# A change to a kernel

A Trainium2 kernel in raw Bass. Each change is traced through the code before it is run; then its result is given, and at the end why.

## The inputs

From the reference program:

~~~python
D_MODEL = 1024
BATCH = 1
SEQ = 512
DEPTH = 1
HEAD_DIM = 64
MIX_WIDTH = D_MODEL
ATTN_WIDTH = MIX_WIDTH // 2
FOURIER_WIDTH = MIX_WIDTH - ATTN_WIDTH
N_FOURIER_GROUPS = FOURIER_WIDTH // HEAD_DIM
N_Q_HEADS = ATTN_WIDTH // HEAD_DIM
Q_PER_KV = 4
N_KV_HEADS = N_Q_HEADS // Q_PER_KV
KV_WIDTH = N_KV_HEADS * HEAD_DIM
IN_PROJ_WIDTH = FOURIER_WIDTH + ATTN_WIDTH + 2 * KV_WIDTH
WINDOW = 128
BLOCK = 128
N_BUCKETS = 32
MAX_DISTANCE = 128
N_EXPERTS = 16
CAPACITY_FACTOR = 2
D_EXPERT = 1024
N_ADA = 6
EPS = 1e-6
DEPTH_2 = 2
BLOCK_Q = 128
NORM_EPS = 1e-6
MLA_HEADS = 8
MLA_Q_RANK = 256
MLA_KV_RANK = 128
MLA_NOPE = 64
MLA_ROPE = 32
MLA_V = 64
ROPE_BASE = 10000.0
DIFF_HEADS = 4
DIFF_QK = 64
DIFF_V = 2 * DIFF_QK
DIL_CONFIGS = ((128, 1), (512, 4), (2048, 16))
DIL_GROUPS = len(DIL_CONFIGS)
DIL_HEADS_PER_GROUP = 4
SB_HEADS = 4
D_FF = 2816
CONV_WIDTH = 3
EVEN_IN = sum(EVEN_SPLITS)
EVEN_OUT = MLA_HEADS * MLA_V + DIFF_HEADS * DIFF_V
SB_QKV = SB_HEADS * HEAD_DIM
def setup_inputs(seed=0):
    out = dict(first_inputs(seed))
    for name, value in second_inputs(seed + 1).items():
        if name != "x":
            out[name + "_2"] = value
    return out
def setup_inputs(seed=0):
    import zlib
    import numpy as np
    out = dict(_drawn_inputs(seed))
    spreads = {}
    factors = {'norm_mix_g': 8.0,
     'norm_ffn_g': 5.161,
     'b_fourier': 2.827,
     'q_norm_g': 8.0,
     'k_norm_g': 8.0,
     'sink': 8.0,
     'ev_cq_g_2': 6.716,
     'ev_ckv_g_2': 3.635,
     'ev_lam_k2_2': 34.176,
     'ffn_conv_b_2': 16.749,
     'ev_lam_q1_2': 8.0,
     'ev_lam_k1_2': 8.0,
     'ev_lam_q2_2': 5.296,
     'ev_subln_g_2': 8.0,
     'ev_post_g_2': 6.221,
     'od_pre_g_2': 5.303,
     'od_post_g_2': 6.708,
     'ffn_pre_g_2': 3.275,
     'ffn_post_g_2': 4.685}
    for name, (base, spread) in spreads.items():
        noise = np.random.default_rng([zlib.crc32(name.encode()), seed]).standard_normal(out[name].shape)
        drawn = base * np.exp(spread * noise) if base else spread * noise
        out[name] = __import__('jax').numpy.asarray(drawn.astype(out[name].dtype))
    for name, factor in factors.items():
        out[name] = (out[name] * factor).astype(out[name].dtype)
    return out
~~~

## The kernel

This version passes the check below. Parts that the changes do not touch are left out, as marked.

~~~python
import math
from contextlib import ExitStack
import numpy as np
import concourse.bass as bass
from concourse import mybir
F32 = mybir.dt.float32
F32R = mybir.dt.float32r
ALU = mybir.AluOpType
ACT = mybir.ActivationFunctionType
AX_X = mybir.AxisListType.X
P = 128
S = 512
TT = S // P
D = 1024
DT = D // P
HD = 64
# ... lines 17 to 22 left out
N_EXP, CAP, D_EXP = 16, 64, 1024
# ... lines 24 to 29 left out
SB_H = 4
D_FF = 2816
FT = D_FF // P
HALF = S // 2
# ... lines 34 to 36 left out
SLAB = 2048
# ... lines 38 to 49 left out
    at = {}
    for g, group in enumerate(VEC_GROUPS):
# ... lines 52 to 107 left out
    at, w = {}, 0
    for name, v in table.items():
        at[name] = (w, v.shape[1])
# ... lines 111 to 118 left out
def build(nc, t, out, CONST_AT):
    VEC = vec_columns()
    with ExitStack() as ctx:
# ... lines 122 to 124 left out
        def sem(name):
            if name not in sems:
                sems[name] = ctx.enter_context(nc.semaphore(name))
            return sems[name]
        def alias(name, shape, before=0, dtype=F32R):
# ... lines 130 to 144 left out
        xT = sb("xT", [P, DT, S])
        h_high = alias("h_high", [P, DT, S])
        hT = sb("hT", [P, DT, S])
# ... lines 148 to 158 left out
        SQ = 3
# ... lines 160 to 162 left out
        square = sb("square", [P, SQ, S])
        root = sb("root", [P, S])
        ff_split1 = alias("ff_split1", [P, 2, S])
        rstd = sb("rstd", [P, 2, S])
        normed = rstd
        WORK = 19616
        LOW_OD, LOW_FF = 2 * 6 * S + TT * 12 * HD + 4 * S + TT * SB_H * HD, (FT + 8) * S
        low_od, low_ff = (alias(f"low_{n}", [P, DT, S], at) for n, at in (("od", LOW_OD), ("ff", LOW_FF)))
# ... lines 171 to 188 left out
        bank = [ctx.enter_context(nc.psum_tensor(f"bank{i}", [P, S], F32)) for i in range(8)]
        SKEW = BIAS_W + 1
        bias_dram = nc.dram_tensor("bias_rows", (N_HEADS, P, SKEW), F32, kind="Internal").ap()
        def cst(name):
            a, w = CONST_AT[name]
            if a >= FRONT:
                a += SB_CONST - FRONT
            return const[:, a:a + w]
# ... lines 197 to 200 left out
        ident, ones, head_ones = cst("ident"), cst("ones"), cst("head_ones")
        rel, causal = cst("rel"), cst("causal")
        ymix = hT
        def col(name, i=0):
            return vec[:, VEC[name] + i:VEC[name] + i + 1]
        class Area:
            def __init__(self, at=0):
                self.at = at
            def take(self, *shape):
                n = int(np.prod(shape))
                v = work[:, self.at:self.at + n]
                self.at += n
                assert self.at <= WORK, self.at
                if len(shape) == 1:
                    return v
                names = "abcd"[:len(shape)]
                return v.rearrange(f"p ({' '.join(names)}) -> p {' '.join(names)}",
                                   **{x: s for x, s in zip(names, shape)})
        eps_col = small[:, 0:1]
        silu_0 = vec[:, (len(VEC_GROUPS) - 1) * P + 16:(len(VEC_GROUPS) - 1) * P + 16 + 3 * DT].rearrange("p (k r) -> p k r", r=3)
        at = (len(VEC_GROUPS) - 1) * P + 16 + 3 * DT
# ... lines 222 to 229 left out
        inverse_col = small[:, 65:65 + TT]
        sqrt_col = small[:, 70:70 + TT]
# ... lines 232 to 304 left out
        out_even = Area(5 * SLAB).take(DT, S)
# ... lines 306 to 398 left out
        def plan_cols(w, c0, n, used, count):
            kt = w.shape[0] // P
            v = viewed(kt * n, lambda x: x.rearrange("p (k n) -> p k n", k=kt))
            g = plan([(v, w[:, c0:c0 + n].rearrange("(k p) n -> p k n", p=P))], used, count)
            return g, v
# ... lines 404 to 410 left out
        split_slabs = []
# ... lines 412 to 450 left out
        def ready_pe(pe, g):
            if g in split_slabs:
                pe.wait_ge(sem("split_low"), split_slabs.index(g) + 1)
            else:
                loaded(pe, g)
        def split_act(act, n):
            g = split_slabs[n]
            loaded(act, g)
            if high_before[n] is not None:
                act.wait_ge(*high_before[n])
            words = shape_of[g][0]
            act.activation(high_of(n, words), slab_view(g)[:, 0:words], ACT.Copy).then_inc(sem("split_high"), 1)
        def highs(n):
            return n + 1 - (len(od_out) if n > OUT3_SPLIT else 0)
        def split_dve(dve, n):
            g = split_slabs[n]
            dve.wait_ge(sem("split_high"), highs(n))
            words = shape_of[g][0]
            dve.tensor_tensor(ring_low[:, slot_of(g), 0:words], slab_view(g)[:, 0:words], high_of(n, words).bitcast(F32),
                              ALU.subtract).then_inc(sem("split_low"), 1)
# ... lines 471 to 475 left out
               .then_inc(sem("split_high") if part else sem("out_half"), 1)
# ... lines 477 to 487 left out
                dve.wait_ge(sem("split_high"), base + i + 1)
# ... lines 489 to 493 left out
                o.then_inc(sem("split_low"), 1)
# ... lines 495 to 502 left out
                o.then_inc(sem("split_high"), 1)
# ... lines 504 to 511 left out
            dve.tensor_tensor(h_high[:, k, :], ymix[:, k, :], y_high1[:, k, :].bitcast(F32), ALU.subtract).then_inc(sem("out_low"), 1)
# ... lines 513 to 516 left out
            dve.tensor_tensor(h_high[:, k, :], ymix[:, k, :], y_high2[:, k, :].bitcast(F32), ALU.subtract).then_inc(sem("out_low"), 1)
# ... lines 518 to 521 left out
            dve.tensor_tensor(y_odd_low[k], y_odd[k], y_high2[:, k, :].bitcast(F32), ALU.subtract).then_inc(sem("out_low"), 1)
# ... lines 523 to 583 left out
        ev_cq = plan_cols(ew, 0, 256, sem("evin_done"), 2)
        ev_kv = plan_cols(ew, 256, 160, sem("evin_done"), 4)
        ev_dq = [plan_cols(ew, 416 + 256 * j, 256, sem("evin_done"), 4 + 2 * (j + 1)) for j in range(2)]
# ... lines 587 to 593 left out
        ev_dk = [plan_cols(ew, 928 + 256 * j, 256, sem("evin_done"), 8 + 2 * (j + 1)) for j in range(2)]
        wkv = t["ev_w_ukv_2"][0].rearrange("p (h c) -> p h c", h=MLA_H)
        v = slab_view(len(slabs))[:, 0:2 * MLA_H * NOPE].rearrange("p (r n) -> p r n", r=2)
# ... lines 597 to 603 stand in the diff
            for j in range(FT):
                v = viewed(SLAB, lambda x: x.rearrange("p (k b c) -> p k b c", k=DT, b=2))
                pieces = [(v[:, :, b, :], wu[:, D_FF * b + P * j:D_FF * b + P * j + P]
                           .rearrange("(k p) n -> p k n", p=P)) for b in range(2)]
                up.append((plan(pieces, sem("up_done"), 2 * FT * i + 2 * (j + 1)), v))
            for j in range(FT // 2):
                down.append(plan_rows(wd, 2 * j, 2, sem("down_used"), FT * i + 2 * (j + 1)))
            return up, down
        ffn_w = [plan_ffn(0)]
        ow = t["od_w_in_2"][0]
        od_sqk = [plan_cols(ow, 2304 + 256 * j, 256, sem("odin_done"), 2 * (j + 1)) for j in range(2)]
        od_sv = plan_cols(ow, 2816, 256, sem("odin_done"), 4 + TT)
        od_qk = [plan_cols(ow, 256 * j, 256, sem("odin_done"), 8 + 2 * (j + 1)) for j in range(6)]
        od_v = [plan_cols(ow, 1536 + 256 * j, 256, sem("odin_done"), 20 + TT * (j + 1)) for j in range(3)]
        od_out = [plan_cols(t["od_w_out_2"][0], 512 * j, 512, sem("out3_done"), 4 * (j + 1)) for j in range(2)]
        ffn_w.append(plan_ffn(1))
        IN_SPLIT = split(in_u + in_q + [in_kv], first=[(sem("ada_used"), EARLY - 1 + i) for i in range(2)])
        OUT1_SPLIT = split(out1_w)
        EV_SPLIT = split([ev_cq, ev_kv] + ev_dq + ev_dk + ev_dv, third=2, first=[(sem("moe_used"), n) for n in high_free])
        OUT2_SPLIT = split_into(ev_out, (3, 4, 5, 2))
        UP_SPLIT, DOWN_SPLIT = [0, 0], [0, 0]
        UP_SPLIT[0], DOWN_SPLIT[0] = split(ffn_w[0][0], third=2), split(ffn_w[0][1])
# ... lines 626 to 628 left out
        UP_SPLIT[1], DOWN_SPLIT[1] = split(ffn_w[1][0], third=2), split(ffn_w[1][1])
# ... lines 630 to 688 left out
        class Attention:
# ... lines 690 to 725 left out
            def last(self, kind):
# ... lines 727 to 737 left out
        def attention_pe(pe, att, after_scores=None, before_last=None, steps=None):
# ... lines 739 to 773 left out
            def values(u):
                o = bank[att.out_banks[u % len(att.out_banks)]]
                pe.wait_ge(*att.copied(u))
                if u >= len(att.out_banks):
                    pe.wait_ge(*att.out(u - len(att.out_banks)))
                if u >= 2 and units[u - 2].kind == "minus":
                    sub_sum(pe, u - 2 - MLA_UNITS)
                if units[u].kind == "late":
                    pe.wait_ge(sem("att_probs"), 2 * (u0 + u + 1))
                    for r in range(2):
                        pe.matmul(o[HD * r:HD * r + HD, P:2 * P], st_rec[:, u % 4, r:r + 1].to_broadcast([P, HD]), ident,
                                  start=True, stop=True)
                vals = units[u].vals
                for j, pair in enumerate(vals):
                    for r, v in enumerate(pair):
                        m = v.shape[-1]
                        mm = pe.matmul(o[m * r:m * r + m, 0:P], v, att.pt[u % 2][r][:, P * j:P * j + P], start=(j == 0),
                                       stop=(j == len(vals) - 1))
                mm.then_inc(sem("att_pv"), 1)
# ... lines 793 to 816 left out
        def attention_act(act, att, before_unit=None):
            units, s = att.units, att.s
            n, u0 = len(units), att.first
            def exponents(u):
# ... lines 821 to 824 left out
                for r in range(2):
                    row = s[:, u % att.bufs, r, 0:w]
                    src, scale = row, 1.0
                    if att.pe_bias:
                        src, scale = bank[att.score_banks(u)[r]][:, 0:w], att.scale_of(u)
# ... lines 830 to 865 left out
        def attention_dve(dve, mark, att, before_unit=None, steps=None):
# ... lines 867 to 870 left out
            for step in steps or range(n + att.mult_after):
# ... lines 872 to 874 left out
                if step < n:
                    x, b = units[u], u % att.bufs
                    scale = att.scale_of(u)
# ... lines 878 to 915 left out
                if step < n:
                    seen(max_there)
                    dve.tensor_scalar(st_neg[:, u % 4, :], st_max[:, u % 4, :], -scale if att.pe_bias else -1.0, None, ALU.mult).then_inc(sem("att_max"), 1)
                if 0 <= v < n and units[v].kind != "late":
# ... lines 920 to 922 left out
                    if x.kind == "minus":
                        d = v - MLA_UNITS
                        seen(mark(dve.scalar_tensor_tensor(rec[:, 1:2], rec[:, 1:2], neg_lam, den_sub[:, d:d + 1], ALU.mult, ALU.mult)))
                        dve.scalar_tensor_tensor(p0, p1, rec[:, 1:2], p0, ALU.mult, ALU.add).then_inc(sem("att_probs"), 2)
                    else:
                        for r, p in enumerate((p0, p1)):
# ... lines 929 to 933 left out
        DOWN_ORDER = [6, 7, 0, 1, 2, 3, 4, 5]
        NORMS = [("mix", 0, 0, 8), ("qk", 5, 5, 5), ("c", 3, 2, 2)]
        BEFORE = {x[0]: tuple(sum(y[c] for y in NORMS[:i]) for c in range(1, 4)) for i, x in enumerate(NORMS)}
# ... lines 937 to 950 stand in the diff
            (at,) = [e for e, steps in WIDE_STEPS.items() if what in steps[name]]
            steps = WIDE_STEPS[at]
            return sem(at), sum(len(steps[n]) for n in WIDE[:WIDE.index(name)]) + steps[name].index(what) + 1
# ... lines 954 to 956 left out
        def route_step(name):
            (at,) = [e for e, steps in ROUTE_STEPS.items() if name in steps]
            return sem(at), ROUTE_STEPS[at].index(name) + 1
# ... lines 960 to 967 stand in the diff
                act.wait_ge(sem("norm_summed"), BEFORE[name][0] + i - SQ + 1)
            act.activation(square[:, i % SQ, :], norms[n][0][j], ACT.Square).then_inc(sem("norm_squared"), 1)
        def rms_root(act, name, norms, n):
            act.wait_ge(sem("norm_summed"), BEFORE[name][0] + sum(len(x[0]) for x in norms[:n + 1]))
            if n >= 2:
                act.wait_ge(*scaled(name, n - 1))
            act.activation(rstd[:, n % 2, :], bank[6 + n % 2][:, :], ACT.Sqrt, scale=norms[n][2], bias=eps_col)\
               .then_inc(sem("norm_root"), 1)
        def rms_sum(pe, name, norms, n):
            s0, n0, _ = BEFORE[name]
            srcs, m, _ = norms[n]
# ... lines 979 to 981 left out
            for j in range(len(srcs)):
                pe.wait_ge(sem("norm_squared"), s0 + i + j + 1)
                pe.matmul(bank[6 + n % 2][:, :], m, square[:, (i + j) % SQ, :], start=(j == 0), stop=(j == len(srcs) - 1))\
                  .then_inc(sem("norm_summed"), 1)
        def rms_dve(dve, name, n, scale_tiles):
            n0 = BEFORE[name][1]
            dve.wait_ge(sem("norm_root"), n0 + n + 1)
            dve.reciprocal(rstd[:, n % 2, :], rstd[:, n % 2, :]).then_inc(sem("norm_inverse"), 1)
            dve.wait_ge(sem("norm_inverse"), n0 + n + 1)
# ... lines 991 to 1063 stand in the diff
            for k in range(DT + behind):
                if k < len(between):
                    split_act(act, between[k])
                if k < DT:
                    act.wait_ge(*ready(k))
                    act.activation(h_high[:, k, :], xT[:, k, :], ACT.Copy, scale=gain(k)).then_inc(sem("x_gained"), 1)
                if k >= behind:
                    wide_square(act, name, k - behind, xT[:, k - behind, :])
            wide_part(act, name)
            wide_root(act, name)
            split_act(act, third)
            wide_keep(act, name)
        def low_x_dve(dve, name, low, gain, between=()):
            for k in range(DT):
                if k < len(between):
                    split_dve(dve, between[k])
                if k == DT - 2:
                    wide_inverse(dve, name)
                dve.wait_ge(*gained(name, k + 1))
                dve.scalar_tensor_tensor(low[:, k, :], xT[:, k, :], gain(k), h_high[:, k, :].bitcast(F32), ALU.mult, ALU.subtract)\
                   .then_inc(sem("x_low"), 1)
        def start_late_pe(pe, step, name, tiles, early, sums):
            def norm_part(at):
                for what in sums.get(at, ()):
                    if what == "first":
                        wide_sum(pe, name, range(4))
                    if what == "second":
                        wide_sum(pe, name, range(4, DT))
                    if what == "sums":
                        token_sums(pe, name, False)
                    if what == "spread":
                        wide_spread(pe, name)
            for k in range(DT):
                pe.wait_ge(*gained(name, k + 1))
                for i, (g, st, mv, m, w) in enumerate(tiles):
                    if k == 0:
                        pe.wait_ge(sem("split_high"), highs(split_slabs.index(g)))
                    pe.matmul(bank[i][0:m, 0:w], st[3 * k], mv[3 * k], start=(k == 0), stop=False)
                for i, (g, st, mv, m, w) in enumerate(tiles[0:early]):
                    if k == 0:
                        ready_pe(pe, g)
# ... lines 1105 to 1111 stand in the diff
                    for p in range(3 * k + 1 + (i < early), 3 * k + 3):
                        mm = pe.matmul(bank[i][0:m, 0:w], st[p], mv[p], start=False, stop=(p == 3 * DT - 1))
                    if k == DT - 1:
                        mm.then_inc(sem(f"{step}_done"), 1)
                norm_part(DT + k)
        def late_out_dve(dve, step, i, o, m, w, tile=None, scale=1.0):
            dve.wait_ge(sem(f"{step}_done"), i + 1)
            src = bank[i % 4][0:m, 0:w]
            if tile is None:
# ... lines 1121 to 1123 left out
            e.then_inc(sem(f"{step}_copied"), 1)
        def out_norm_act(act, step, name, o, after=None):
            if step != "out2":
                root_table(act)
            for k in range(DT):
                act.wait_ge(sem(f"{step}_done"), k + 1)
                wide_square(act, name, k, bank[k % 4][:, :])
                copy_out(act, step, k, 4, o[:, k, :], P, S)
                if after:
                    after(k)
                if k == DT - 2:
                    wide_part(act, name)
            wide_root(act, name)
# ... lines 1137 to 1140 left out
        def project_pe(pe, name, banks, tiles, ready=None, within=None, after=None, started=0, skip=0):
            for i, (g, st, mv, m, w) in enumerate(tiles):
                if i < skip:
                    continue
                ready_pe(pe, g)
                if i >= len(banks):
                    pe.wait_ge(sem(f"{name}_copied"), i - len(banks) + 1)
                for kt in range(started if i < len(banks) else 0, len(st)):
                    if ready and i == 0:
                        pe.wait_ge(*ready(kt))
                    mm = pe.matmul(bank[banks[i % len(banks)]][0:m, 0:w], st[kt], mv[kt], start=(kt == 0),
                                   stop=(kt == len(st) - 1))
                    if within and i == len(tiles) - 1 and 2 * (kt + 1) == len(st):
                        within()
                mm.then_inc(sem(f"{name}_done"), 1)
                if after:
                    after(i)
        def start_pe(pe, banks, tiles, kts, after=None, begun=0):
            for i, b in enumerate(banks):
                g, st, mv, m, w = tiles[i]
# ... lines 1161 to 1165 left out
        def features(gv, src, c0, n=P):
            g, v = gv
            kt = v.shape[1]
            return (g, [v[:, k, c0:c0 + n] for k in range(kt)], [src[:, k, :] for k in range(kt)], n, S)
        def tokens(gv, src, i, c0, n):
            g, v = gv
            kt = v.shape[1]
# ... lines 1173 to 1175 left out
        def split_features(g, low, pick, kt=DT, y=h_high):
# ... lines 1177 to 1179 left out
        def split_columns(gv, low, c0, n=P):
# ... lines 1181 to 1186 left out
        def copy_out(eng, name, i, nb, o, m, w, scale=1.0):
            eng.wait_ge(sem(f"{name}_done"), i + 1)
            src = bank[i % nb][0:m, 0:w]
# ... lines 1190 to 1236 left out
        def sb_after_pe(pe, h):
            pe.wait_ge(sem("sb_low"), h + 1)
            for later in SB_AFTER:
                kt = later[0]
# ... lines 1241 to 1277 left out
        def sb_strict_dve(dve, v):
            strict = cst("strict").unsqueeze(1).to_broadcast([P, 2, P])
            early = v[:, 0:2 * S].rearrange("p (a b) -> p a b", b=S)[:, :, 0:P]
# ... lines 1281 to 1329 left out
        def _(sp):
            sp.dma_start(const[:, 0:FIRST], t["const"][:, 0:FIRST]).then_inc(sem("const_loaded"), 16)
            def load(g):
                pieces, _, _ = slabs[g]
                for h in (g, g + 1) if MOE_0 <= g < MOE_0 + MOE_N else (g,):
                    if before_in_slot[h] is not None:
                        _, used, count = slabs[before_in_slot[h]]
# ... lines 1337 to 1379 left out
        def _(pool):
# ... lines 1381 to 1407 left out
        def _(pe):
# ... lines 1409 to 1463 left out
                    pe.wait_ge(sem("split_high"), IN_SPLIT + 1)
                for i, (_, st, mv, m, w) in enumerate(begun):
                    pe.matmul(bank[i][0:m, 0:w], st[3 * k], mv[3 * k], start=(k == 0), stop=False)
            pe.wait_ge(sem("split_low"), IN_SPLIT + 1)
# ... lines 1468 to 1530 left out
                pe.wait_ge(sem("split_high"), OUT1_SPLIT + m // 2 + 1)
# ... lines 1532 to 1538 left out
                        pe.wait_ge(sem("out_low"), k + 1)
                    pe.matmul(bank[m % 4][:, :], w_hi[:, k, :], h_high[:, k, :], start=False, stop=False)
                pe.wait_ge(sem("split_low"), OUT1_SPLIT + m // 2 + 1)
# ... lines 1542 to 1611 left out
            def gate_up_pe(i, e, w):
# ... lines 1613 to 1615 left out
                up = w // 2 % 2
# ... lines 1617 to 1753 left out
            pe.wait_ge(*EVEN_A.out(EVEN_A.last("late")))
            out2_tiles = [split_features(g, h_high, lambda v, k, c=c: v[:, k, P * c:P * c + P], y=y_high2) for g, _ in ev_out for c in range(2)]
            def sub_norm(i):
# ... lines 1757 to 1759 left out
                if i == 1:
                    pe.wait_ge(sem("sub_dve"), 2)
                    for v in range(16):
                        i = DIFF_ORDER[v % TT]
                        mm = pe.matmul(bank[4 + v // TT][:, P * i:P * i + P], inv_sub[:, v:v + 1].to_broadcast([P, P]),
                                       ident, start=True, stop=True)
                        if v % TT == TT - 1:
# ... lines 1767 to 1785 stand in the diff
                    ready_pe(pe, g)
                    if n >= 6:
                        pe.wait_ge(sem("up_scaled"), 2 * FT * i + n - 5)
                    for k in range(len(st)):
                        mm = pe.matmul(bank[n % 6][:, :], st[k], mv[k], start=(k == 0), stop=(k == len(st) - 1))
                    mm.then_inc(sem("up_done"), 1)
                pe.wait_ge(sem("up_scaled"), 2 * FT * i + 2 * FT)
                for j, (g, _) in enumerate(down):
# ... lines 1794 to 1840 left out
                    pe.wait_ge(sem("out_low"), 2 * DT + 2)
# ... lines 1842 to 1845 left out
            pe.wait_ge(sem("out_low"), 2 * DT + 3)
            start_pe(pe, [0, 1, 2, 3], out3_tiles, 9, begun=4)
            project_pe(pe, "out3", [0, 1, 2, 3], out3_tiles, started=9, ready=lambda k: (sem("out_low"), 2 * DT + 4), within=lambda: wide_sum(pe, "odpost", range(4, 7)),
                       after=lambda i: wide_sum(pe, "odpost", range(4)) if i == 4 else None)
# ... lines 1850 to 1876 left out
        def _(act):
# ... lines 1878 to 1881 left out
            def copy_vec(g):
                n = sum(x[1] for x in VEC_GROUPS[g])
                act.wait_ge(sem("vec_turned"), len(VEC_GROUPS) if g else 1)
                src = bank[6][:, P * (g - 1):P * (g - 1) + n] if g else bank[1][:, 0:n]
# ... lines 1886 to 1998 left out
            def gathered_act(i, j):
                act.wait_ge(sem("x_turned_e"), 2 * i + j + 1)
                for k in range(4 * j, 4 * j + 4):
                    act.activation(x_in[:, k, :], bank[X_BANK[j]][:, P * (k % 4):P * (k % 4) + P], ACT.Identity,
                                   scale=pair_gain[:, k:k + 1], bias=pair_shift[:, k:k + 1]).then_inc(sem("xin_copied"), 1)
# ... lines 2004 to 2068 left out
            for n in range(TT):
                act.wait_ge(sem("mlak_done"), TT + n + 1)
                act.activation(v_mla[:, n, :], bank[4 + n][:, :], ACT.Copy).then_inc(sem("mlak_copied"), 1)
# ... lines 2072 to 2082 left out
            act.wait_ge(*EVEN_A.out(EVEN_A.last("minus")))
            root_table(act)
            act.wait_ge(sem("sub_dve"), 1)
            act.activation(var_sub, var_sub, ACT.Sqrt).then_inc(sem("sub_root"), 1)
# ... lines 2087 to 2101 stand in the diff
                        split_act(act, UP_SPLIT[i] + j + 2)
                    for b in range(2):
                        f = FT * b + j
                        n = 2 * j + b
# ... lines 2106 to 2108 left out
                        act.activation(conv[:, j % 2, b, :], u_ff[:, j % 2, b, :], ACT.Identity,
                                       scale=vec[:, cw + 88 + f:cw + 89 + f], bias=vec[:, cb + f:cb + f + 1])\
# ... lines 2111 to 2161 left out
        def _(dve):
# ... lines 2163 to 2279 left out
            src = aff_T[0:N_EXP, :]
            for r in range(CAP // 8):
# ... lines 2282 to 2284 left out
                src = dst
# ... lines 2286 to 2414 left out
            dve.reciprocal(inv_sub, var_sub).then_inc(sem("sub_dve"), 1)
# ... lines 2416 to 2418 left out
                dve.scalar_tensor_tensor(y, y, subln_g, bank[4 + h][:, :], ALU.mult, ALU.mult).then_inc(sem("sub_dve"), 1)
            for k in range(4, DT):
                dve.wait_ge(sem("sub_dve"), 2 + k - 3)
# ... lines 2422 to 2430 stand in the diff
                for j in range(FT):
                    for b in range(2):
                        f = FT * b + j
                        n = 2 * j + b
                        dve.wait_ge(sem("up_done"), 2 * FT * i + n + 1)
                        dve.tensor_tensor(u_ff[:, j % 2, b, :], bank[n % 6][:, :], root[:, :], ALU.mult)\
# ... lines 2437 to 2442 left out
                    for b in range(2):
# ... lines 2444 to 2448 left out
                        link(dve.scalar_tensor_tensor(y[:, 1:S], u[:, 0:S - 1], vec[:, cw + 44 + f:cw + 45 + f], y[:, 1:S],
                                                      ALU.mult, ALU.add))
                        dve.scalar_tensor_tensor(y[:, 2:S], u[:, 0:S - 2], vec[:, cw + f:cw + f + 1], y[:, 2:S],
                                                 ALU.mult, ALU.add).then_inc(sem("up_conv"), 1)
                    dve.wait_ge(sem("up_silu"), FT * i + j + 1)
                    dve.wait_ge(sem("up_conv"), 2 * FT * i + 2 * j + 2)
                    dve.tensor_tensor(ff[:, j, :], conv[:, j % 2, 0, :], conv[:, j % 2, 1, :], ALU.mult)\
                       .then_inc(sem("up_act"), 1)
# ... lines 2457 to 2463 stand in the diff
                    add_normed_dve(dve, "fpost0", out_ff, lambda k: col("ffn_post_g_2", k))
            dve.wait_ge(*added("evpost"))
            ffn_dve(0)
            dve.wait_ge(*added("fpost0"))
            split_dve(dve, OD_SPLIT + 1)
            low_x_dve(dve, "odpre", low_od, lambda k: col("od_pre_g_2", k))
            split_dve(dve, OD_SPLIT + 2)
            dve.wait_ge(*wide_step("odpre", "kept"))
# ... lines 2472 to 2476 left out
            for i, (o, m, w) in enumerate(odin_out):
                if i == 4:
                    dve.wait_ge(*inverted("odpre"))
# ... lines 2480 to 2536 left out
~~~

## The check

Each version is built for the chip and then run in the instruction-level simulator with its race detector on. The run must end, and the outputs must be finite and agree with the reference within bounds. A version can fail by a data race, a semaphore race, a deadlock, NaN or inf, wrong values, a read of memory that it has not written, or a refusal by the build. The simulator fills memory that was never written with NaN and refuses most reads of bytes that still belong to an earlier tile.

## Change 1, to the kernel above

~~~diff
--- before.py
+++ after.py
@@ -597,7 +597,7 @@
         ev_ukv = (plan([(v[:, r, :].rearrange("p (h c) -> p h c", h=MLA_H), wkv[:, :, NOPE * r:NOPE * r + NOPE]) for r in range(2)],
                        sem("mlak_done"), 2 * TT), v)
         ev_dv = [plan_cols(ew, 1440 + 256 * j, 256, sem("evin_done"), 12 + TT * (j + 1)) for j in range(2)]
-        ev_out = [plan_cols(t["ev_w_out_2"][0], 256 * j, 256, sem("out2_done"), 2 * (j + 1)) for j in range(4)]
+        ev_out = [plan_cols(t["ev_w_out_2"][0], 256 * j, 256, sem("out2_done"), 8 * (j // 2) + 4 + 2 * (j % 2 + 1)) for j in range(4)]
         def plan_ffn(i):
             up, down = [], []
             wu, wd = t["ffn_w_up_2"][i], t["ffn_w_down_2"][i]
@@ -937,14 +937,34 @@
         WIDE = ["mix", "ffn", "evpre", "evpost", "fpre0", "fpost0", "odpre", "odpost", "fpre1", "fpost1"]
         LATE = ["evpre", "fpre0", "odpre", "fpre1"]
         POST = ["evpost", "fpost0", "odpost"]
-        WIDE_STEPS = {"wide_act": {n: ["part", "root"] + ["kept"] * (n in LATE) for n in WIDE},
-                      "wide_pe": {n: ["first", "second", "sums"] + ["spread"] * (n not in ("ffn", "fpost1")) for n in WIDE}}
+        HALVED = {"evpost": "fpre0"}
+        def parts(name):
+            return (0, 1) if name in HALVED or name in HALVED.values() else (None,)
+        def sum_parts(name):
+            return (0, 1) if name in HALVED else (None,)
+        def at_of(h):
+            return slice(0, S) if h is None else slice(HALF * h, HALF * h + HALF)
+        def tokens_of(h):
+            return range(TT) if h is None else range(2 * h, 2 * h + 2)
+        def of_half(what, h):
+            return what if h is None else f"{what}{h}"
+        def before_of(names, name, of=parts):
+            return sum(len(of(n)) for n in names[:names.index(name)])
+        WIDE_STEPS = {"wide_act": {n: [of_half(x, h) for h in sum_parts(n) for x in ("part", "root")] + ["kept"] * (n in LATE) for n in WIDE},
+                      "wide_pe": {n: [of_half(x, h) for h in sum_parts(n) for x in ["first", "second", "sums"]
+                                      + ["spread"] * (n not in ("ffn", "fpost1"))] for n in WIDE}}
         moe_square = TwoParts(*(Area(TOK_AT + TT * D + 2 * S * i).take(2, S) for i in range(2)), Area(HOT_AT + DT // 2 * S).take(2, S), square[:, 1:3, :])
         post_square = Area(DT * S).take(DT, S)
-        even_square = Area(7 * SLAB).take(DT, S)
+        even_square = ([Area(LOW_FF).take(DT, HALF)[:, k, :] for k in range(DT)]
+                       + [square[:, 1 + k // 2, HALF * (k % 2):HALF * (k % 2) + HALF] for k in range(4)]
+                       + [Area(7 * SLAB).take(4, HALF)[:, k, :] for k in range(4)])
         assert HOT_AT + 6 * S <= MOE_END
-        def squared(name, k):
-            return {"mix": hT, "ffn": moe_square, "evpost": even_square, "fpost0": hT, "fpost1": hT}.get(name, post_square)[:, k, :]
+        def squared(name, k, h=None):
+            if h is not None:
+                return even_square[DT * h + k]
+            return {"mix": hT, "ffn": moe_square, "fpost0": hT, "fpost1": hT}.get(name, post_square)[:, k, :]
+        def squares(name, n, h=None):
+            return sem("wide_squared"), DT * (before_of(WIDE, name, sum_parts) + (h or 0)) + n
         WIDE_PART = square[:, 0, :]
         SUM_BANK, SPREAD_BANK = 6, 7
         def wide_step(name, what):
@@ -960,8 +980,8 @@
         def scaled(name, n=1):
             return sem("norm_scaled"), BEFORE[name][2] + n
         X_TOKEN_BANK, OUT_TOKEN_BANK = ((7, 0), (1, 2)), ((3, 4), (5, 6))
-        def added(name, k=DT):
-            return sem("x_added"), DT * POST.index(name) + k
+        def added(name, k=DT, h=None):
+            return sem("x_added"), DT * (before_of(POST, name) + (len(parts(name)) - 1 if h is None else h)) + k
         def rms_square(act, name, norms, n, j):
             i = sum(len(x[0]) for x in norms[:n]) + j
             if i >= SQ:
@@ -991,73 +1011,113 @@
             for o, x, g in scale_tiles:
                 e = dve.scalar_tensor_tensor(o, x, g, rstd[:, n % 2, :], ALU.mult, ALU.mult)
             e.then_inc(sem("norm_scaled"), 1)
-        def wide_square(act, name, k, x):
-            act.activation(squared(name, k), x, ACT.Square).then_inc(sem("wide_squared"), 1)
-        def wide_part(act, name):
-            act.wait_ge(*wide_step(name, "second"))
-            act.activation(WIDE_PART, bank[SUM_BANK][:, :], ACT.Copy).then_inc(wide_step(name, "part")[0], 1)
-        def wide_root(act, name):
-            act.wait_ge(*wide_step(name, "sums"))
-            act.activation(sqrt_col, bank[SUM_BANK][:, 0:TT], ACT.Sqrt, scale=1.0 / D, bias=eps_col)\
-               .then_inc(wide_step(name, "root")[0], 1)
+        def wide_square(act, name, k, x, h=None):
+            act.activation(squared(name, k, h), x, ACT.Square).then_inc(sem("wide_squared"), 1)
+        def wide_part(act, name, h=None):
+            at = at_of(h)
+            act.wait_ge(*wide_step(name, of_half("second", h)))
+            act.activation(WIDE_PART[:, at], bank[SUM_BANK][:, at], ACT.Copy).then_inc(wide_step(name, of_half("part", h))[0], 1)
+        def wide_root(act, name, h=None):
+            i0, i1 = tokens_of(h)[0], tokens_of(h)[-1] + 1
+            act.wait_ge(*wide_step(name, of_half("sums", h)))
+            act.activation(sqrt_col[:, i0:i1], bank[SUM_BANK][:, i0:i1], ACT.Sqrt, scale=1.0 / D, bias=eps_col)\
+               .then_inc(wide_step(name, of_half("root", h))[0], 1)
         def root_table(act):
             act.activation(idle_col, eps_col, ACT.Sqrt)
         def wide_keep(act, name):
             act.wait_ge(*wide_step(name, "spread"))
             act.activation(root[:, :], bank[SPREAD_BANK][:, :], ACT.Copy).then_inc(wide_step(name, "kept")[0], 1)
-        def wide_sum(pe, name, ks):
-            pe.wait_ge(sem("wide_squared"), DT * WIDE.index(name) + ks[-1] + 1)
+        def wide_sum(pe, name, ks, h=None):
+            pe.wait_ge(*squares(name, ks[-1] + 1, h))
             for k in ks:
                 j = k % 4
-                mm = pe.matmul(bank[SUM_BANK][32 * j:32 * j + 32, :], ones[:, 0:32], squared(name, k), start=(k < 4), stop=True,
+                mm = pe.matmul(bank[SUM_BANK][32 * j:32 * j + 32, at_of(h)], ones[:, 0:32], squared(name, k, h), start=(k < 4), stop=True,
                                skip_group_check=True)
-            mm.then_inc(wide_step(name, "first" if ks[0] == 0 else "second")[0], 1)
+            mm.then_inc(wide_step(name, of_half("first" if ks[0] == 0 else "second", h))[0], 1)
         def keep_busy(pe, b, n, w=S):
             for _ in range(n):
                 pe.matmul(bank[b][:, 0:w], ident, const[:, 0:w], start=True, stop=True)
-        def token_sums(pe, name, last):
-            pe.wait_ge(*wide_step(name, "part"))
-            for i in range(TT):
-                mm = pe.matmul(bank[SUM_BANK][:, i:i + 1], WIDE_PART[:, P * i:P * i + P], cst("group")[:, 0:1], start=(i == 0),
+        def token_sums(pe, name, last, h=None):
+            i0 = tokens_of(h)[0]
+            pe.wait_ge(*wide_step(name, of_half("part", h)))
+            for i in tokens_of(h):
+                mm = pe.matmul(bank[SUM_BANK][:, i:i + 1], WIDE_PART[:, P * i:P * i + P], cst("group")[:, 0:1], start=(i == i0),
                                stop=not last, skip_group_check=True)
             if last:
-                pe.wait_ge(sem("wide_squared"), DT * WIDE.index(name) + DT)
-                for i in range(TT):
-                    mm = pe.matmul(bank[SUM_BANK][:, i:i + 1], squared(name, DT - 1)[:, P * i:P * i + P], ones[:, 0:1], start=False, stop=True,
-                                   skip_group_check=True)
-            mm.then_inc(wide_step(name, "sums")[0], 1)
-        def wide_inverse(dve, name):
-            dve.wait_ge(*wide_step(name, "root"))
-            dve.reciprocal(inverse_col, sqrt_col).then_inc(sem("wide_inverse"), 1)
-        def inverted(name):
-            return sem("wide_inverse"), WIDE.index(name) + 1
-        def wide_spread(pe, name):
-            pe.wait_ge(*inverted(name))
-            for i in range(TT):
+                pe.wait_ge(*squares(name, DT, h))
+                for i in tokens_of(h):
+                    mm = pe.matmul(bank[SUM_BANK][:, i:i + 1], squared(name, DT - 1, h)[:, P * (i - i0):P * (i - i0) + P], ones[:, 0:1],
+                                   start=False, stop=True, skip_group_check=True)
+            mm.then_inc(wide_step(name, of_half("sums", h))[0], 1)
+        def wide_inverse(dve, name, h=None):
+            i0, i1 = tokens_of(h)[0], tokens_of(h)[-1] + 1
+            dve.wait_ge(*wide_step(name, of_half("root", h)))
+            dve.reciprocal(inverse_col[:, i0:i1], sqrt_col[:, i0:i1]).then_inc(sem("wide_inverse"), 1)
+        def inverted(name, h=None):
+            return sem("wide_inverse"), before_of(WIDE, name, sum_parts) + (h or 0) + 1
+        def wide_spread(pe, name, h=None):
+            pe.wait_ge(*inverted(name, h))
+            for i in tokens_of(h):
                 mm = pe.matmul(bank[SPREAD_BANK][:, P * i:P * i + P], inverse_col[:, i:i + 1].to_broadcast([P, P]), ident, start=True,
                                stop=True)
-            mm.then_inc(wide_step(name, "spread")[0], 1)
+            mm.then_inc(wide_step(name, of_half("spread", h))[0], 1)
         def wide_scale(dve, name, gain):
             dve.wait_ge(*wide_step(name, "spread"))
             for k in range(DT):
                 dve.scalar_tensor_tensor(h_in[:, k, :], xT[:, k, :], gain(k), bank[SPREAD_BANK][:, :], ALU.mult, ALU.mult)\
                    .then_inc(sem("norm_scaled"), 1)
-        def add_normed_dve(dve, name, src, gain):
-            wide_inverse(dve, name)
-            dve.wait_ge(*wide_step(name, "spread"))
-            t0 = DT * POST.index(name)
+        def add_normed_dve(dve, name, src, gain, h=None):
+            at = at_of(h)
+            wide_inverse(dve, name, h)
+            dve.wait_ge(*wide_step(name, of_half("spread", h)))
+            t0 = DT * (before_of(POST, name) + (h or 0))
             for k in range(DT + 1):
                 if k < DT:
                     if k >= 2:
-                        dve.wait_ge(*added(name, k - 1))
-                    dve.scalar_tensor_tensor(normed[:, k % 2, :], src[:, k, :], gain(k), bank[SPREAD_BANK][:, :], ALU.mult, ALU.mult)\
+                        dve.wait_ge(*added(name, k - 1, h))
+                    dve.scalar_tensor_tensor(normed[:, k % 2, at], src[:, k, at], gain(k), bank[SPREAD_BANK][:, at], ALU.mult, ALU.mult)\
                        .then_inc(sem("norm_tile"), 1)
                 if k >= 1:
                     dve.wait_ge(sem("norm_tile"), t0 + k)
-                    dve.tensor_tensor(xT[:, k - 1, :], xT[:, k - 1, :], normed[:, (k - 1) % 2, :], ALU.add)\
+                    dve.tensor_tensor(xT[:, k - 1, at], xT[:, k - 1, at], normed[:, (k - 1) % 2, at], ALU.add)\
                        .then_inc(sem("x_added"), 1)
-        def gained(name, k):
-            return sem("x_gained"), DT * LATE.index(name) + k
+        def gained(name, k, h=None):
+            return sem("x_gained"), DT * (before_of(LATE, name) + (h or 0)) + k
+        def lowered(name, k, h=None):
+            return sem("x_low"), DT * (before_of(LATE, name) + (h or 0)) + k
+        def gain_half_act(act, name, post, k, h, gain):
+            at = at_of(h)
+            act.wait_ge(*added(post, k + 1, h))
+            act.activation(h_high[:, k, at], xT[:, k, at], ACT.Copy, scale=gain(k)).then_inc(sem("x_gained"), 1)
+        def low_half_dve(dve, name, low, k, h, gain):
+            at = at_of(h)
+            dve.wait_ge(*gained(name, k + 1, h))
+            dve.scalar_tensor_tensor(low[:, k, at], xT[:, k, at], gain(k), h_high[:, k, at].bitcast(F32), ALU.mult, ALU.subtract)\
+               .then_inc(sem("x_low"), 1)
+        def start_halves_pe(pe, step, name, tiles, early, sums):
+            for h in range(2):
+                at = at_of(h)
+                for k in range(DT):
+                    pe.wait_ge(*gained(name, k + 1, h))
+                    for i, (g, st, mv, m, _) in enumerate(tiles):
+                        if k == 0:
+                            pe.wait_ge(sem("split_high"), highs(split_slabs.index(g)))
+                        pe.matmul(bank[i][0:m, at], st[3 * k], mv[3 * k][:, at], start=(k == 0), stop=False)
+                    for i, (g, st, mv, m, _) in enumerate(tiles[0:early]):
+                        if k == 0:
+                            ready_pe(pe, g)
+                        pe.matmul(bank[i][0:m, at], st[3 * k + 1], mv[3 * k + 1][:, at], start=False, stop=False)
+                    sums(h, k)
+                for k in range(DT):
+                    pe.wait_ge(*lowered(name, k + 1, h))
+                    for i, (g, st, mv, m, _) in enumerate(tiles):
+                        if k == 0:
+                            ready_pe(pe, g)
+                        for p in range(3 * k + 1 + (i < early), 3 * k + 3):
+                            mm = pe.matmul(bank[i][0:m, at], st[p], mv[p][:, at], start=False, stop=(p == 3 * DT - 1))
+                        if k == DT - 1 and h:
+                            mm.then_inc(sem(f"{step}_done"), 1)
+                    sums(h, DT + k)
         def gain_x_act(act, name, ready, gain, third, behind=0, between=()):
             if not between:
                 root_table(act)
@@ -1105,7 +1165,7 @@
                     pe.matmul(bank[i][0:m, 0:w], st[3 * k + 1], mv[3 * k + 1], start=False, stop=False)
                 norm_part(k)
             for k in range(DT):
-                pe.wait_ge(sem("x_low"), DT * LATE.index(name) + k + 1)
+                pe.wait_ge(*lowered(name, k + 1))
                 for i, (g, st, mv, m, w) in enumerate(tiles):
                     if k == 0:
                         ready_pe(pe, g)
@@ -1767,19 +1827,52 @@
                             mm.then_inc(sem("sub_summed"), 1)
             pe.wait_ge(sem("out_low"), DT + 4)
             start_pe(pe, [0, 1, 2, 3], out2_tiles, 12, sub_norm)
-            project_pe(pe, "out2", [0, 1, 2, 3], out2_tiles, started=12, ready=lambda k: (sem("out_low"), DT + k // 3 + 1),
-                       within=lambda: wide_sum(pe, "evpost", range(4, 7)),
-                       after=lambda i: wide_sum(pe, "evpost", range(4)) if i == 4 else None)
-            keep_busy(pe, 4, 1, HALF)
-            token_sums(pe, "evpost", True)
-            keep_busy(pe, 4, 1, HALF)
-            wide_spread(pe, "evpost")
-            keep_busy(pe, 4, 3)
+            def out2_half(i, h, within=None):
+                g, st, mv, m, _ = out2_tiles[i]
+                at = at_of(h)
+                ready_pe(pe, g)
+                if i >= 4:
+                    pe.wait_ge(sem("out2_copied"), 4 * h + i - 4 + 1)
+                for kt in range(0 if i >= 4 else 12, len(st)):
+                    if i == 0 and h == 0:
+                        pe.wait_ge(sem("out_low"), DT + kt // 3 + 1)
+                    if within and 2 * kt == len(st):
+                        within()
+                    mm = pe.matmul(bank[i % 4][0:m, at], st[kt], mv[kt][:, at], start=(kt == 0), stop=(kt == len(st) - 1))
+                mm.then_inc(sem("out2_done"), 1)
+            for h in range(2):
+                for i in range(4):
+                    out2_half(i, h)
+            out2_half(4, 0, lambda: wide_sum(pe, "evpost", range(4), 0))
+            out2_half(5, 0)
+            out2_half(6, 0)
+            out2_half(7, 0, lambda: wide_sum(pe, "evpost", range(4, 7), 0))
+            out2_half(4, 1, lambda: token_sums(pe, "evpost", True, 0))
+            wide_spread(pe, "evpost", 0)
+            out2_half(5, 1, lambda: wide_sum(pe, "evpost", range(4), 1))
+            out2_half(6, 1)
+            out2_half(7, 1, lambda: wide_sum(pe, "evpost", range(4, 7), 1))
+            def even_end(h, k):
+                if (h, k) == (0, 1):
+                    token_sums(pe, "evpost", True, 1)
+                if (h, k) == (0, 4):
+                    wide_spread(pe, "evpost", 1)
+                if (h, k) == (1, 3):
+                    wide_sum(pe, "fpre0", range(4))
+                if (h, k) == (1, DT - 1):
+                    wide_sum(pe, "fpre0", range(4, DT))
+                if (h, k) == (1, DT):
+                    token_sums(pe, "fpre0", False)
+                if (h, k) == (1, DT + 6):
+                    wide_spread(pe, "fpre0")
             def ffn_pe(i):
                 up, down = ffn_w[i]
                 up_tiles = [split_features(g, low_ff, lambda v, k, b=b: v[:, k, b, :]) for g, _ in up for b in range(2)]
-                start_late_pe(pe, "up", f"fpre{i}", up_tiles[0:4], 2,
-                              {3: ["first"], DT - 1: ["second"], DT: ["sums"], DT + 6: ["spread"]})
+                if i == 0:
+                    start_halves_pe(pe, "up", "fpre0", up_tiles[0:4], 2, even_end)
+                else:
+                    start_late_pe(pe, "up", f"fpre{i}", up_tiles[0:4], 2,
+                                  {3: ["first"], DT - 1: ["second"], DT: ["sums"], DT + 6: ["spread"]})
                 for n, (g, st, mv, _, _) in enumerate(up_tiles):
                     if n < 4:
                         continue
@@ -2087,15 +2180,46 @@
             for k in range(4, DT):
                 act.wait_ge(sem("sub_dve"), 2 + k - 3)
                 out2_high_act(act, k)
-            out_norm_act(act, "out2", "evpost", out_even, lambda k: split_act(act, UP_SPLIT[0] + (k - 1) // 2) if k in (1, 3) else None)
+            def out2_act(i, h):
+                at = at_of(h)
+                act.wait_ge(sem("out2_done"), 8 * (i // 4) + 4 * h + i % 4 + 1)
+                wide_square(act, "evpost", i, bank[i % 4][:, at], h)
+                act.activation(out_even[:, i, at], bank[i % 4][:, at], ACT.Copy).then_inc(sem("out2_copied"), 1)
+            def up_gain(k):
+                return col("ffn_pre_g_2", k)
+            for n, (i, h) in enumerate([(i, h) for h in range(2) for i in range(4)] + [(i, 0) for i in range(4, 7)]):
+                out2_act(i, h)
+                if n in (1, 3):
+                    split_act(act, UP_SPLIT[0] + n // 2)
+            wide_part(act, "evpost", 0)
+            out2_act(7, 0)
+            wide_root(act, "evpost", 0)
+            out2_act(4, 1)
+            out2_act(5, 1)
+            for k in range(5):
+                gain_half_act(act, "fpre0", "evpost", k, 0, up_gain)
+            out2_act(6, 1)
+            for k in range(5, DT):
+                gain_half_act(act, "fpre0", "evpost", k, 0, up_gain)
+            wide_part(act, "evpost", 1)
+            out2_act(7, 1)
+            wide_root(act, "evpost", 1)
+            for k in range(DT):
+                gain_half_act(act, "fpre0", "evpost", k, 1, up_gain)
+                wide_square(act, "fpre0", k, xT[:, k, :])
+            wide_part(act, "fpre0")
+            wide_root(act, "fpre0")
+            split_act(act, UP_SPLIT[0] + 2)
+            wide_keep(act, "fpre0")
             def last_x(i):
                 act.wait_ge(sem("x_last_turned"), i + 1)
                 for j in range(2):
                     act.activation(x_tok[:, i, S * j:S * j + S], bank[X_TOKEN_BANK[i % 2][j]][:, :], ACT.Copy)\
                        .then_inc(sem("x_last_copied"), 1)
             def ffn_act(i):
-                gain_x_act(act, f"fpre{i}", lambda k: added(("evpost", "odpost")[i], k + 1),
-                           lambda k: col("ffn_pre_g_2", DT * i + k), UP_SPLIT[i] + 2)
+                if i:
+                    gain_x_act(act, f"fpre{i}", lambda k: added(("evpost", "odpost")[i], k + 1),
+                               lambda k: col("ffn_pre_g_2", DT * i + k), UP_SPLIT[i] + 2)
                 cb, cw = VEC["ffn_conv_b_2"] + 44 * i, VEC["ffn_conv_w_2"] + 132 * i
                 for j in range(FT):
                     if j:
@@ -2422,9 +2546,15 @@
                 out2_low_dve(dve, k)
             for n in range(2):
                 split_dve(dve, UP_SPLIT[0] + n)
-            add_normed_dve(dve, "evpost", out_even, lambda k: col("ev_post_g_2", k))
+            for h in range(2):
+                add_normed_dve(dve, "evpost", out_even, lambda k: col("ev_post_g_2", k), h)
+                for k in range(DT):
+                    if h and k == DT - 2:
+                        wide_inverse(dve, "fpre0")
+                    low_half_dve(dve, "fpre0", low_ff, k, h, lambda k: col("ffn_pre_g_2", k))
             def ffn_dve(i):
-                low_x_dve(dve, f"fpre{i}", low_ff, lambda k: col("ffn_pre_g_2", DT * i + k))
+                if i:
+                    low_x_dve(dve, f"fpre{i}", low_ff, lambda k: col("ffn_pre_g_2", DT * i + k))
                 split_dve(dve, UP_SPLIT[i] + 2)
                 dve.wait_ge(*wide_step(f"fpre{i}", "kept"))
                 cw = VEC["ffn_conv_w_2"] + 132 * i
@@ -2457,7 +2587,7 @@
                 down_halves(i, lambda k: ff_low_dve(dve, i, k), lambda n: split_dve(dve, n))
                 for n, m in enumerate(DOWN_ORDER):
                     gain = 1.0 if i == 0 else col("ffn_post_g_2", DT + m)
-                    dve.wait_ge(sem("wide_squared"), DT * WIDE.index(f"fpost{i}") + n + 1)
+                    dve.wait_ge(*squares(f"fpost{i}", n + 1))
                     dve.tensor_scalar(out_ff[:, m, :], bank[m][:, :], gain, None, ALU.mult).then_inc(sem("down_copied"), 1)
                 dve.wait_ge(sem("down_copied"), DT * i + DT)
                 if i == 0:
~~~

### Trace

1. The hunks in order.
 - `ev_out` release counts on `out2_done` become 6, 8, 14, 16 (was 2, 4, 6, 8).
 - New half helpers; `WIDE_STEPS` for evpost doubled; `even_square` becomes 16 half tiles in `work` at LOW_FF, in `square` rows 1 and 2, and in `work` at 7*SLAB; `squares` replaces the literal counts.
 - `added` counts by parts.
 - wide_* functions and `add_normed_dve` gain `h`; new `gain_half_act`, `low_half_dve`, `start_halves_pe`.
 - `start_late_pe` uses `lowered`.
 - PE: out2 by halves into banks 0-3, `even_end`, halved up start.
 - ACT: explicit out2/fpre0 sequence. DVE: two halves of add plus low. Down loop uses `squares`.

2. Count of `out2_done`. PE order: (0..3,h0) gives 1..4, (0..3,h1) 5..8, then 4,5,6,7 of h0 give 9..12, and 4..7 of h1 give 13..16. ACT waits `8 * (i // 4) + 4 * h + i % 4 + 1`: i=0,h=1 gives 5; i=4,h=0 gives 9; i=7,h=1 gives 16. These match. Slab release: j=0 holds tiles 0,1, last read by (1,h1) at count 6; formula 0+4+2=6. j=1: 8. j=2: tiles 4,5, (5,1) at 14: 8+4+2=14. j=3: 16. PE completes in order, so all are right. The low and high copies of split slabs reuse slots by these same counts or by left-out `high_before` entries; `UP_SPLIT[0]` highs are third=2, and their release rule is not printed.

3. `out2_copied`. ACT order: (0..3,h0) 1..4, (0..3,h1) 5..8, (4,0),(5,0),(6,0) 9..11, (7,0) 12, (4,1) 13 and so on. PE tile (4,0) waits 1, (7,0) waits 4, (4,1) waits 4+1=5, (7,1) waits 8. Bank i%4, half h then copied: right for bytes. Does a bank conflict appear? At (0,h1) PE writes bank 0 columns 256-511 while ACT reads bank 0 columns 0-255 for (0,h0), started by `out2_done` >= 1. The Trainium skill's PSUM page states two engines on one bank and quadrant at once collide, even with disjoint columns. PE after finishing (0,0) goes to (1,0),(2,0),(3,0), then (0,1), without any wait for `out2_copied`, since `if i >= 4` guards it. For i=0 the tile h0 has kt 12..23, at 256 columns: 12 matmuls. Then three tiles of 12 matmuls, about 36*256/2.4 = 3.8 us, before (0,1). ACT does Square plus Copy of 256 columns, about 0.4-0.5 us each, per tile, starting after `out2_done` 1. So tile 0 is read within a microsecond; the ordering is by timing only.
 A race detector that judges collisions by order would object, while one that judges by bytes or by actual time would not.

4. Is the same structure present elsewhere? Banks 0-3 after start_pe: (1,1) against ACT reading bank 1. (3,0) is read by ACT while PE is in (0,1): different banks. ACT also performs `split_act` of a slab (2048 words, about 1.9 us) at n=1 and n=3. Sequence: tile 0 done at T, tile 1 T+1.3, split, tile 2 T+2.6, tile 3 T+3.8; ACT about T+0.9, T+2.2, split to T+4.1, tile 2 to T+5.0, tile 3 to T+5.9, split to 7.8. PE writes (0,1) T+3.8-5.1, (1,1) to 6.4, (2,1) to 7.7, (3,1) to 9. Bank 2 is written from T+6.4, ACT done at 5.0; bank 3 from 7.7, ACT done 5.9. Next, (4,0) writes bank 0 from T+9 with 24 matmuls, while ACT reads (0,1) after 7.8 to 8.7: (1,1) 9.6, (2,1) 10.5. (4,0) waits only `out2_copied` 1. PE begins bank 0 at T+9; ACT finished (0,1) at 8.7: very close. (5,0) begins at T+11.6 against ACT's bank 1 at 9.6. Timing avoids overlap narrowly, but no semaphore does.
 Does the passing code leave same-bank pairs unordered? The gathered and `attention` parts use bank columns too: `values` writes `o[..., P:2*P]` and `o[...,0:P]` after waits. Printed lines do not settle it. In `token_sums`/`wide_part` all is ordered.

5. Within the h1 phases: PE (4,1) writes bank 0 columns 256.. after (7,0); ACT reads (4,0) bank 0 columns 0-255 on count 9. No wait links (4,1)'s first matmuls to that read: before them its only wait for a copy is `out2_copied` 5. PE has 3 tiles of 24 matmuls (7.7 us) between, again timing only. At `start_halves_pe`, matmuls with `start=(k == 0)` write bank 0 half 0 while ACT still may read (4,1) bank 0 half 1 (`out2_copied` 13). PE waits `gained(fpre0,1,0)`; ACT program order puts out2_act(4,1) and (5,1) before the gains, so banks 0 and 1 are finished, but out2_act(6,1) comes after gain k=4 and out2_act(7,1) after k=7.
 PE at h=0,k=0 writes bank 2 and bank 3 columns 0-255, having waited only `x_gained` of k=0. ACT later reads bank 2 columns 256-511 in out2_act(6,1), and bank 3 in (7,1). Here the overlap is by design: ACT reads bank 2 while PE runs k=1..4 matmuls into bank 2 columns 0-255. Bytes are disjoint, engines are different, no semaphore orders them.

6. Is `has_written` harmed there? The skill says a `start` matmul clears bits over the whole 2 KiB bank in its quadrants. Out2 pattern: start_pe opened groups in banks 0-3 over full width S with kt 0..11. (0,h0) continues kt 12 with start False, then (0,h1) too: bits still set. (4,0) start clears the whole bank 0; half 1 of tile 0 was already complete, data kept. For up: h0 starts bank i, accumulates all k, then h1 starts and clears half 0's bits, after half 0 finished with its k=DT-1 matmul. Fine. (7,1) in bank 3 is complete before PE's start: program order. Data is untouched by clearing.

7. SUM_BANK 6. wide_sum h0 writes columns 0-255 of bank 6; `token_sums` h0 writes columns 0,1 with start at i0 after the part; ACT root reads columns 0:2. wide_sum(range(4),1) in (5,1) writes columns 256-511, after `wide_spread` waited inverted 0, which follows root. Ordered. token_sums h1 writes columns 2,3 after part1 read; wide_sum second k=4..6 start False adds onto bits: bits set by first for columns 256+. No start occurs between, since token_sums(…,0) runs before first1. Good. `stop=not last` with last sums adding ok.

8. SPREAD_BANK 7. `wide_spread(evpost,1)` at even_end (0,4), in the h0 gained loop, writes bank 7 columns 256-511 with start. Its wait is inverted(1), which DVE does after `low_half_dve` for all h0 k, hence after reading bank 7 half 0. But PE at (0,4) waits inverted 1, which needs DVE to finish low h0 for all k, needing gained k=7, ACT, which needs `added` h0, DVE: no dependence on PE. ACT root1 needs sums1 (PE (0,1)), which needs squares 8 of h1 from out2_act(7,1), which is after gains h0: PE waits there; ACT wide_part 1 needs second1, PE (7,1) done. No cycle. Bank 7 is safe.

9. `squared` buffers. LOW_FF tiles: area of 8*256 words, LOW_FF=30*512=15360 to 17408; assert `WORK` 19616 fine. low_ff alias covers 15360..19456 or lies lower by `at`; `sb` alias at LOW_FF is low_ff itself, [P,8,512]. low_ff k=0 writes h0 at 15360.. after gained; even_square h0 tiles (k 0..7, 256 each) occupy 15360-17407, read by PE up to token_sums h0, before spread 0, before DVE add: ordered. h1 tiles: four in `square` rows 1,2; four at 7*SLAB=14336..15359. out_even is 5*2048=10240..14335. Disjoint from low_ff. fpre0 squares use post_square at 4096..8191; they follow root1, hence all of PE's out2 reads. WIDE_PART is row 0. Clear.

10. `ACT` act h1: gain writes h_high h1 columns; out2 low operands use `h_high` (split_features low=h_high), read by PE until (7,1). gain_half_act(k,0) writes `h_high[:, k, 0:256]` while PE runs (5,1),(6,1) reading `mv[kt][:, 256:]` of h_high: disjoint columns. Order for h0 columns: last read (7,0); spread0 comes after it. h1 gains follow root1, after (7,1). Closed. low_ff h0 likewise.

11. DVE: `wide_inverse(fpre0)` at h1,k=6 needs fpre0 root, which needs PE at (1,8) token_sums, after `lowered(fpre0,1,1)`; that is given at k=0. ACT part needs second at (1,7). No cycle. `sqrt_col` h1 distinct columns; inverse_col rewritten by fpre0 after spread1. normed is `rstd`: h1 k=0 overwrites other columns. x_low totals 16 for fpre0, matched by `before_of(LATE)`.

12. Weighing. Values, counts and cycles close. The riskiest access is PE writing banks 2 and 3 (up, h0) while ACT reads the other half in `out2_act(6,1)` and `out2_act(7,1)`. If PE's first matmuls at k=0 start only after `x_gained`, ACT's bank 2 read comes after five gains; PE's matmuls per k (6 of 256 columns, about 0.65 us) are bursts after each gain, and PE at k=4 or k=1 may be blocked: (0,1) calls token_sums 1, waiting squares of (7,1). So after k=1 PE stops until out2_act(7,1)'s square is done, then token_sums and k=2 resume while ACT copies bank 3 columns 256-511: PE's k=2 reaches bank 3 after banks 0 to 2. The wait reaches the Square, not the Copy: `wide_square` precedes the copy, which lasts about 0.4 us, and the two token matmuls plus three k=2 matmuls take roughly that. This is a real unordered same-bank pair, near-certain to overlap in time.
 The forecast is a bank conflict between the tensor and scalar engines, reported as a data race.

Verdict before the run: it fails with a data race (chance of passing: 40 in 100).

### Result

The version failed with a data race.

~~~text
PsumBankConflict: PSUM bank conflict (core 0): PE WRITE(bank0) and the earlier Activation READ(bank0) both use PSUM bank 0, partitions 0-31, and nothing orders them: the earlier instruction is Activation instruction #595 and engine PE is only synchronized with Activation instructions through #593.
Prior Instruction I-11716 : ACT Activation out=[dt.float32@work_set+10240:[[19616, 128], [1, 256]]] in=[dt.float32@bank0_set:[[512, 128], [1, 256]], 0, 1, 0] func=ActivationFunctionType.Copy  update:S[out2_copied]++1
Current Instruction I-4996 :  PE Matmult wait:S[split_low]>=18 out=[dt.float32@bank0_set+256:[[512, 128], [1, 256]]] in=[dt.float32r@y_high2_set+2304:[[4096, 128], [1, 256]], dt.float32r@ring_low_set+7168:[[12288, 128], [1, 128]]] start_tensor_calc=False stop_tensor_calc=False tile_size=(128, 128) tile_position=(0, 0) 
~~~

## Trying a fix

Step 3 found it: Activation #595 is the tile 0 copy (work+10240), PE's write the second half (bank0+256). Steps 4 and 5 hold its siblings. Copy-count waits and up tiles outside banks 2 and 3 cure them; `squares` also needs the interleaved count, 11 instead of 7.

~~~diff
--- before.py
+++ after.py
@@ -965,5 +965,7 @@
             return {"mix": hT, "ffn": moe_square, "fpost0": hT, "fpost1": hT}.get(name, post_square)[:, k, :]
         def squares(name, n, h=None):
-            return sem("wide_squared"), DT * (before_of(WIDE, name, sum_parts) + (h or 0)) + n
+            if h is not None:
+                n = 8 * ((n - 1) // 4) + 4 * h + (n - 1) % 4 + 1
+            return sem("wide_squared"), DT * before_of(WIDE, name, sum_parts) + n
         WIDE_PART = square[:, 0, :]
         SUM_BANK, SPREAD_BANK = 6, 7
@@ -1103,9 +1105,9 @@
                         if k == 0:
                             pe.wait_ge(sem("split_high"), highs(split_slabs.index(g)))
-                        pe.matmul(bank[i][0:m, at], st[3 * k], mv[3 * k][:, at], start=(k == 0), stop=False)
+                        pe.matmul(bank[(i + 4) % 6][0:m, at], st[3 * k], mv[3 * k][:, at], start=(k == 0), stop=False)
                     for i, (g, st, mv, m, _) in enumerate(tiles[0:early]):
                         if k == 0:
                             ready_pe(pe, g)
-                        pe.matmul(bank[i][0:m, at], st[3 * k + 1], mv[3 * k + 1][:, at], start=False, stop=False)
+                        pe.matmul(bank[(i + 4) % 6][0:m, at], st[3 * k + 1], mv[3 * k + 1][:, at], start=False, stop=False)
                     sums(h, k)
                 for k in range(DT):
@@ -1115,5 +1117,5 @@
                             ready_pe(pe, g)
                         for p in range(3 * k + 1 + (i < early), 3 * k + 3):
-                            mm = pe.matmul(bank[i][0:m, at], st[p], mv[p][:, at], start=False, stop=(p == 3 * DT - 1))
+                            mm = pe.matmul(bank[(i + 4) % 6][0:m, at], st[p], mv[p][:, at], start=False, stop=(p == 3 * DT - 1))
                         if k == DT - 1 and h:
                             mm.then_inc(sem(f"{step}_done"), 1)
@@ -1832,6 +1834,7 @@
                 at = at_of(h)
                 ready_pe(pe, g)
-                if i >= 4:
-                    pe.wait_ge(sem("out2_copied"), 4 * h + i - 4 + 1)
+                n = 8 * (i // 4) + 4 * h + i % 4
+                if n >= 4:
+                    pe.wait_ge(sem("out2_copied"), n - 3)
                 for kt in range(0 if i >= 4 else 12, len(st)):
                     if i == 0 and h == 0:
@@ -1881,5 +1884,5 @@
                         pe.wait_ge(sem("up_scaled"), 2 * FT * i + n - 5)
                     for k in range(len(st)):
-                        mm = pe.matmul(bank[n % 6][:, :], st[k], mv[k], start=(k == 0), stop=(k == len(st) - 1))
+                        mm = pe.matmul(bank[(n + 4 * (i == 0)) % 6][:, :], st[k], mv[k], start=(k == 0), stop=(k == len(st) - 1))
                     mm.then_inc(sem("up_done"), 1)
                 pe.wait_ge(sem("up_scaled"), 2 * FT * i + 2 * FT)
@@ -2564,5 +2567,5 @@
                         n = 2 * j + b
                         dve.wait_ge(sem("up_done"), 2 * FT * i + n + 1)
-                        dve.tensor_tensor(u_ff[:, j % 2, b, :], bank[n % 6][:, :], root[:, :], ALU.mult)\
+                        dve.tensor_tensor(u_ff[:, j % 2, b, :], bank[(n + 4 * (i == 0)) % 6][:, :], root[:, :], ALU.mult)\
                            .then_inc(sem("up_scaled"), 1)
                     if j:
~~~

Each half tile now waits for the copy four places earlier, the last reader of its bank. Early up tiles use banks 4, 5, 0 and 1, whose readers precede the first gain; banks 2 and 3 return after both halves. Squares are counted in issue order. Every copy awaited comes before ACT's next dependence on PE, so no cycle appears. Left-out slot rules and the halved buffers could still hide a fault, but a pass is likelier. Chance of passing: 76 in 100.

The patched version stopped with an error in the simulator.

~~~text
RuntimeError: I-4997: start=False matmul into bank0 outside an open accumulation group in that PSUM bank (none started, already stopped, or the data belongs to another group): missing start=True?
~~~

### A second try, on top of the first

The run shows the bank conflict gone and a fault that it hid. I-4997, by order likely `out2_half(0, 1)` at kt=12, uses start=False in bank0. `start_pe` opened one group there over the full width; `out2_half(0, 0)` closed it with stop=True at kt=23, so the second half continues a closed group. The change's split of tiles 0 to 3 set it off, and all four banks share it. Those tiles need one stop before any read, so they finish at full width; tiles 4 to 7, which start their own groups, stay halved. `out2_done` then counts 1 to 4, 5 to 8 and 9 to 12, and slabs release at 2, 4, 10 and 12. `out2_copied` keeps 16 counts: tile 4 waits for 5 and 9.

~~~diff
--- before.py
+++ after.py
@@ -598,5 +598,5 @@
                        sem("mlak_done"), 2 * TT), v)
         ev_dv = [plan_cols(ew, 1440 + 256 * j, 256, sem("evin_done"), 12 + TT * (j + 1)) for j in range(2)]
-        ev_out = [plan_cols(t["ev_w_out_2"][0], 256 * j, 256, sem("out2_done"), 8 * (j // 2) + 4 + 2 * (j % 2 + 1)) for j in range(4)]
+        ev_out = [plan_cols(t["ev_w_out_2"][0], 256 * j, 256, sem("out2_done"), 8 * (j // 2) + 2 * (j % 2 + 1)) for j in range(4)]
         def plan_ffn(i):
             up, down = [], []
@@ -1834,9 +1834,8 @@
                 at = at_of(h)
                 ready_pe(pe, g)
-                n = 8 * (i // 4) + 4 * h + i % 4
-                if n >= 4:
-                    pe.wait_ge(sem("out2_copied"), n - 3)
+                if i >= 4:
+                    pe.wait_ge(sem("out2_copied"), 4 * h + i + 1)
                 for kt in range(0 if i >= 4 else 12, len(st)):
-                    if i == 0 and h == 0:
+                    if i == 0:
                         pe.wait_ge(sem("out_low"), DT + kt // 3 + 1)
                     if within and 2 * kt == len(st):
@@ -1844,7 +1843,6 @@
                     mm = pe.matmul(bank[i % 4][0:m, at], st[kt], mv[kt][:, at], start=(kt == 0), stop=(kt == len(st) - 1))
                 mm.then_inc(sem("out2_done"), 1)
-            for h in range(2):
-                for i in range(4):
-                    out2_half(i, h)
+            for i in range(4):
+                out2_half(i, None)
             out2_half(4, 0, lambda: wide_sum(pe, "evpost", range(4), 0))
             out2_half(5, 0)
@@ -2186,5 +2184,5 @@
             def out2_act(i, h):
                 at = at_of(h)
-                act.wait_ge(sem("out2_done"), 8 * (i // 4) + 4 * h + i % 4 + 1)
+                act.wait_ge(sem("out2_done"), 4 * h * (i >= 4) + i + 1)
                 wide_square(act, "evpost", i, bank[i % 4][:, at], h)
                 act.activation(out_even[:, i, at], bank[i % 4][:, at], ACT.Copy).then_inc(sem("out2_copied"), 1)
~~~

Tiles 0 to 3 close their groups exactly as the passing kernel did, and every later half starts its own group. Both halves of an early tile are read after its single stop; tile 4 waits for both copies. The up halves also each begin with start=True, and the sums already skip the group check. Count arithmetic closes without a cycle. What remains is a fault further on, in left-out slot rules or buffer reuse. Chance of passing: 77 in 100.

The patched version passed the check.

The run confirms the first-tile groups and shows no race left; it was not run on a chip. The patch cures the fault but gives up halves for tiles 0 to 3, and tile 4 waits through both early `split_act` calls. No run tested the `squares` or bank hunks alone. `start_pe`'s flags are a guess at left-out lines. "Each half tile now waits" is false: (0,0) to (3,0) did not. "Those tiles need one stop before any read" is more than the runs show: the message refuses a continued group, not an early read. ACT's tile order could be mended too.

## Why change 1 failed

Rule, from the message and the Trainium skill's PSUM page: two engines on one bank and quadrant must be ordered, even at disjoint columns. The original kernel was protected by whole tiles, one copy per tile, and `project_pe`'s wait for that copy before tiles 4 to 7 rewrite the banks.

Second rule, from the simulator: a matmul with start=False needs a group still open in its bank, unless it passes `skip_group_check=True`, as `wide_sum` does. On hardware `last_mm` has no effect, by the same page, so this refusal is the simulator's own.

Third rule: a threshold must count the increments in the order in which ACT issues them. `squares` took the eight h0 squares of evpost to come first, but the h1 squares of tiles 0-3 come before the h0 squares of tiles 4-7. No run reported this fault.

On a chip, PSUM_COLLISION needs simultaneous access. PE has three tiles between the halves, so harm from this pair depends on timing (not run).

The trace in hindsight. The forecast was right. Step 3 decided it, naming the exact pair and the missing wait. Step 12 then put other pairs forward, banks 2 and 3.

Step 12 is false in "Values, counts and cycles close": the h0 waits 7 and 8 needed 11 and 12. Step 6 weighed only the `has_written` bits, not the stop flag; the first try's run showed that the simulator refuses the second half after the first half's stop.

Step 5 is false in "having waited only `x_gained` of k=0" and in "while PE runs k=1..4 matmuls into bank 2". Inside (7,1), PE waits for h1 count 15, the square of (6,1), which follows five gains. In bank 2, only the Copy of (6,1) stays unordered with the up start. For the same reason step 12 is false where it has PE's up matmuls come in bursts after each of the first five gains: PE is still at (6,1) or (7,1) then. Step 10 is false in "while PE runs (5,1),(6,1)": the gains follow `out2_act(5, 1)`, which waits for (5,1) to be done, so PE is at (6,1) or later; its conclusion on disjoint columns holds. Step 8's "no dependence on PE" is too strong, since the h0 add needs `wide_spread(pe, "evpost", 0)` and the last gains follow `out2_act(6, 1)`; both rest on PE work issued before the up start, so there is still no cycle. The bank 3 pair is unordered as stated; the patched version keeps the up start off banks 2 and 3.

The timings in steps 3, 4, 5 and 12 are estimates. The result settles step 3's doubt: the checker judges by order. Step 2 left the unprinted release rules open.

To carry over. When a PSUM tile is split into halves that stay in one bank, check that each PE write to that bank is ordered, before or after, against every access of another engine to either half. For the simulator, check also that no half closes a group which the other half continues, unless the group check is skipped. Also recount every semaphore threshold against the new interleaved order of increments.
